# A change to a kernel

A Trainium2 kernel in Tile. Each change is traced through the code before it is run; then its result is given, and at the end why.

## The inputs

From the reference program:

~~~python
D_MODEL = 1024
BATCH = 1
SEQ = 512
DEPTH = 2
CHUNK = 64
N_MIXERS = 2
N_CONV_LAYERS = (DEPTH + 1) // 2
N_SSD_LAYERS = DEPTH // 2
N_MOD = 6
EPS = 1e-6
SC_WIDTH = 3
M_EXPAND = 2
M_D_INNER = M_EXPAND * D_MODEL
M_HEAD_DIM = 64
M_N_HEADS = M_D_INNER // M_HEAD_DIM
M_N_GROUPS = 8
M_HEADS_PER_GROUP = M_N_HEADS // M_N_GROUPS
M_D_STATE = 128
M_CONV_WIDTH = 4
M_CONV_DIM = M_D_INNER + 2 * M_N_GROUPS * M_D_STATE
M_IN_DIM = M_D_INNER + M_CONV_DIM + M_N_HEADS
SSD_CHUNK = CHUNK
D_FF = -(-8 * D_MODEL // (3 * 256)) * 256
kernel_name = "hybrid_shortconv_ssd_streaming_trunk"
_drawn_inputs = setup_inputs
def setup_inputs(seed: int = 0) -> dict:
    key = jax.random.key(seed)
    ks = jax.random.split(key, 20)
    f32 = jnp.float32
    nrm = lambda k, shape, scale: jax.random.normal(k, shape, f32) * scale
    dt_init = jnp.exp(jax.random.uniform(ks[11], (N_SSD_LAYERS, M_N_HEADS), f32,
                                         np.log(1e-3), np.log(1e-1)))
    return {
        "x": nrm(ks[0], (BATCH, SEQ, D_MODEL), 1.0),
        "c": nrm(ks[1], (BATCH, D_MODEL), 1.0),
        "ada_w": nrm(ks[2], (D_MODEL, DEPTH * N_MOD * D_MODEL), 0.5 * D_MODEL ** -0.5),
        "ada_b": nrm(ks[3], (DEPTH * N_MOD * D_MODEL,), 0.02),
        "norm_g": 1.0 + nrm(ks[4], (DEPTH, 4, D_MODEL), 0.02),
        "a_w_in": nrm(ks[5], (N_CONV_LAYERS, D_MODEL, 3 * D_MODEL), D_MODEL ** -0.5),
        "a_conv_w": nrm(ks[6], (N_CONV_LAYERS, SC_WIDTH, D_MODEL), SC_WIDTH ** -0.5),
        "a_w_out": nrm(ks[7], (N_CONV_LAYERS, D_MODEL, D_MODEL), D_MODEL ** -0.5),
        "m_w_in": nrm(ks[8], (N_SSD_LAYERS, D_MODEL, M_IN_DIM), D_MODEL ** -0.5),
        "m_conv_w": nrm(ks[9], (N_SSD_LAYERS, M_CONV_WIDTH, M_CONV_DIM), M_CONV_WIDTH ** -0.5),
        "m_conv_b": nrm(ks[10], (N_SSD_LAYERS, M_CONV_DIM), 0.02),
        "m_dt_bias": dt_init + jnp.log(-jnp.expm1(-dt_init)),
        "m_a_log": jnp.log(jax.random.uniform(ks[12], (N_SSD_LAYERS, M_N_HEADS), f32, 1.0, 16.0)),
        "m_d": 1.0 + nrm(ks[13], (N_SSD_LAYERS, M_N_HEADS), 0.1),
        "m_norm_g": 1.0 + nrm(ks[14], (N_SSD_LAYERS, M_D_INNER), 0.02),
        "m_w_out": nrm(ks[15], (N_SSD_LAYERS, M_D_INNER, D_MODEL), M_D_INNER ** -0.5),
        "f_w_in": nrm(ks[16], (DEPTH, D_MODEL, 2 * D_FF), D_MODEL ** -0.5),
        "f_w_out": nrm(ks[17], (DEPTH, D_FF, D_MODEL), D_FF ** -0.5),
    }
def setup_inputs(seed=0):
    import zlib
    import numpy as np
    out = dict(_drawn_inputs(seed))
    spreads = {}
    factors = {'norm_g': 2.715, 'm_conv_b': 8.0, 'm_d': 28.264, 'm_norm_g': 42.831}
    for name, (base, spread) in spreads.items():
        noise = np.random.default_rng([zlib.crc32(name.encode()), seed]).standard_normal(out[name].shape)
        drawn = base * np.exp(spread * noise) if base else spread * noise
        out[name] = __import__('jax').numpy.asarray(drawn.astype(out[name].dtype))
    for name, factor in factors.items():
        out[name] = (out[name] * factor).astype(out[name].dtype)
    return out
~~~

## The kernel

This version passes the check below.

~~~python
from contextlib import ExitStack
import concourse.bass as bass
import concourse.tile as tile
from concourse import mybir
from concourse.masks import make_identity, make_upper_triangular
from concourse._compat import with_exitstack
F32 = mybir.dt.float32
F32R = mybir.dt.float32r
AF = mybir.ActivationFunctionType
ALU = mybir.AluOpType
AX = mybir.AxisListType
PSUM = bass.MemoryType.PSUM
DRAM = bass.MemoryType.DRAM
P = 128
T = 512
D = 1024
KD = D // P
DFF = 2816
NF = DFF // P
DIN = 2048
NH = 32
HD = 64
NG = 8
NCH = 4
EPS = 1e-6
HALVES = (slice(0, 256), slice(256, 512))
FULL = slice(0, 512)
MUL, ADD, SUB = ALU.mult, ALU.add, ALU.subtract
@with_exitstack
def trunk_kernel(
    ctx: ExitStack,
    tc: tile.TileContext,
    x, c, ada_w, ada_b, norm_g, a_w_in, a_conv_w, a_w_out, m_w_in, m_conv_w,
    m_conv_b, m_dt_bias, m_a_log, m_d, m_norm_g, m_w_out, f_w_in, f_w_out,
    out,
):
    nc = tc.nc
    dma = nc.sync.dma_start
    act, dve, pe, pool = nc.scalar, nc.vector, nc.tensor, nc.gpsimd
    consts = ctx.enter_context(tc.tile_pool(name="consts", bufs=1))
    ps = ctx.enter_context(tc.tile_pool(name="ps", bufs=4, space=PSUM))
    dram = ctx.enter_context(tc.tile_pool(name="dram", bufs=1, space=DRAM))
    wst_p = ctx.enter_context(tc.tile_pool(name="wst", bufs=2))
    whl_p = ctx.enter_context(tc.tile_pool(name="whl", bufs=4))
    hp = ctx.enter_context(tc.tile_pool(name="hp", bufs=1))
    tmp = ctx.enter_context(tc.tile_pool(name="tmp", bufs=4))
    def mm_ps(name):
        return ps.tile([P, T], F32, tag="mm", name=name, bufs=4)
    def aux_ps(name, shape=(P, T)):
        return ps.tile(list(shape), F32, tag="aux", name=name, bufs=4)
    def t2(name):
        return tmp.tile([P, T], F32, tag="t2", name=name, bufs=4)
    ident = consts.tile([P, P], F32, name="ident")
    make_identity(nc, ident)
    ones = consts.tile([P, P], F32, name="ones")
    pool.memset(ones, 1.0)
    mask = consts.tile([P, P], F32, name="mask")
    make_upper_triangular(nc, mask)
    eps_t = consts.tile([P, 1], F32, name="eps")
    pool.memset(eps_t, EPS)
    rows1 = consts.tile([112, P], F32, name="rows1")
    rows2 = consts.tile([P, P], F32, name="rows2")
    rows3 = consts.tile([P, P], F32, name="rows3")
    dma(rows1[0:8, :], c.rearrange("b (r p) -> (b r) p", p=P))
    dma(rows1[8:72, :], norm_g.rearrange("i k (r p) -> (i k r) p", p=P))
    dma(rows1[72:96, :], a_conv_w.rearrange("i k (r p) -> (i k r) p", p=P))
    dma(rows1[96:112, :], m_norm_g.rearrange("i (r p) -> (i r) p", p=P))
    dma(rows2[0:96, :], ada_b.rearrange("(r p) -> r p", p=P))
    dma(rows2[96:128, :], m_conv_b.rearrange("i (r p) -> (i r) p", p=P))
    dma(rows3, m_conv_w.rearrange("i k (r p) -> (i k r) p", p=P))
    d16 = consts.tile([16, 2], F32, name="d16")
    dma(d16, m_d.rearrange("i (r p) -> (i r) p", p=2))
    alog = consts.tile([NH, 1], F32, name="alog")
    dma(alog, m_a_log.rearrange("i (r p) -> (i r) p", p=1))
    dtb = consts.tile([NH, 1], F32, name="dtb")
    dma(dtb, m_dt_bias.rearrange("i (r p) -> (i r) p", p=1))
    cols1 = consts.tile([P, 112], F32, name="cols1")
    cols2 = consts.tile([P, P], F32, name="cols2")
    cols3 = consts.tile([P, P], F32, name="cols3")
    for rws, cls, n in ((rows1, cols1, 112), (rows2, cols2, P), (rows3, cols3, P)):
        pt = aux_ps("ptr")
        pe.transpose(pt[:, :n], rws[:n, :], ident[:n, :n])
        dve.tensor_copy(cls, pt[:, :n])
    csil = consts.tile([P, KD], F32, name="csil")
    act.activation(csil, cols1[:, 0:8], AF.Silu)
    norm_c = cols1[:, 8:72]
    acw = cols1[:, 72:96]
    mng = cols1[:, 96:112]
    adab = cols2[:, 0:96]
    mcb = cols2[:, 96:128]
    mcw = cols3
    d_rows = consts.tile([16, 2, HD], F32, name="d_rows")
    dve.tensor_copy(d_rows, d16.unsqueeze(2).to_broadcast([16, 2, HD]))
    dcol = consts.tile([P, 16], F32, name="dcol")
    pt = aux_ps("ptd")
    pe.transpose(pt[:, :16], d_rows.rearrange("p a b -> p (a b)"), ident[:16, :16])
    dve.tensor_copy(dcol, pt[:, :16])
    mods = consts.tile([P, 96], F32, name="mods")
    acol = consts.tile([P, 32], F32, name="acol")
    gcol = consts.tile([P, 32], F32, name="gcol")
    xT = [hp.tile([P, T], F32, name=f"x{j}", tag=f"x{j}") for j in range(KD)]
    yT = [hp.tile([P, T], F32, name=f"y{j}", tag=f"y{j}") for j in range(KD)]
    def ada_finish(acc, ncol, dst):
        n = ncol // P
        pt = aux_ps("ada_ps")
        for b in range(n):
            pe.transpose(pt[:, b * P:(b + 1) * P], acc[:, b * P:(b + 1) * P], ident)
        dve.tensor_reduce(dst, pt[:, :ncol].rearrange("p (a b) -> p a b", b=P), axis=AX.X, op=ADD)
    def ada_madd(acc, w, k):
        if k == 0:
            dve.tensor_scalar(acc, w, csil[:, 0:1], None, MUL)
        else:
            dve.scalar_tensor_tensor(acc, w, csil[:, k:k + 1], acc, MUL, ADD)
    def ada_set(col0):
        acc = t2("ada_acc")
        for kh in range(2):
            st = wst_p.tile([P, 4, 512], F32, tag="wst", name="ada_st")
            dma(st, ada_w[kh * 512:(kh + 1) * 512, col0:col0 + 512].rearrange("(k p) f -> p k f", p=P))
            for k in range(4):
                ada_madd(acc, st[:, k, :], kh * 4 + k)
        q = col0 // P
        ada_finish(acc, 512, mods[:, q:q + 4])
        dve.tensor_add(mods[:, q:q + 4], mods[:, q:q + 4], adab[:, q:q + 4])
        s, r = divmod(q, 24)
        kind, j = divmod(r, 8)
        if kind == 1:
            dve.scalar_tensor_tensor(acol[:, s * 8 + j:s * 8 + j + 4], mods[:, q:q + 4], 1.0,
                                     ncol(s, 0, j, 4), ADD, MUL)
        elif kind == 2:
            dve.tensor_mul(gcol[:, s * 8 + j:s * 8 + j + 4], mods[:, q:q + 4], ncol(s, 1, j, 4))
    def ncol(s, post, j, n=1):
        i, sub = divmod(s, 2)
        o = (i * 4 + sub * 2 + post) * 8 + j
        return norm_c[:, o:o + n]
    def ada_first(j):
        acc = tmp.tile([P, 2, P], F32, tag="ada0", name="ada0", bufs=1)
        st = wst_p.tile([P, 8, 2, P], F32, tag="wst", name="ada_st0")
        for b in range(2):
            dma(st[:, :, b, :], ada_w[:, b * D + j * P:b * D + (j + 1) * P].rearrange("(k p) f -> p k f", p=P))
        for k in range(KD):
            ada_madd(acc, st[:, k], k)
        m2 = mods[:, 0:16].rearrange("p (a b) -> p a b", b=8)[:, :, j]
        ada_finish(acc.rearrange("p a b -> p (a b)"), 256, m2)
        dve.tensor_add(m2, m2, adab[:, 0:16].rearrange("p (a b) -> p a b", b=8)[:, :, j])
        dve.scalar_tensor_tensor(acol[:, j:j + 1], mods[:, 8 + j:9 + j], 1.0, ncol(0, 0, j), ADD, MUL)
    def split_w(src, dst, nk):
        act.copy(dst[:, 0, :nk, :], src)
        dve.tensor_tensor(dst[:, 1, :nk, :], src, dst[:, 0, :nk, :].bitcast(F32), SUB)
    def load_w(srcs, nk, k0, held=None):
        st = wst_p.tile([P, 8, 256], F32, tag="wst", name="wst")
        o = 0
        for m, c0, n in srcs:
            dma(st[:, :nk, o:o + n], m[k0 * P:(k0 + nk) * P, c0:c0 + n].rearrange("(k p) f -> p k f", p=P))
            o += n
        res = []
        for b in range(o // P):
            if held is None:
                w = whl_p.tile([P, 2, 8, P], F32R, tag="whl", name="whl")
                split_w(st[:, :nk, b * P:(b + 1) * P], w, nk)
                res.append((w, nk, 0))
            else:
                k = 0
                while k < nk:
                    n = min(4, nk - k)
                    w = held()
                    split_w(st[:, k:k + n, b * P:(b + 1) * P], w, n)
                    res.append((w, n, k)) if k == 0 else res.append((w, n, k))
                    k += n
        return res
    def mm3(dst, w, kk, a, sl, start, stop):
        pe.matmul(dst, w[:, 0, kk, :], a[:, 0, sl], start=start, stop=False)
        pe.matmul(dst, w[:, 0, kk, :], a[:, 1, sl], start=False, stop=False)
        pe.matmul(dst, w[:, 1, kk, :], a[:, 0, sl], start=False, stop=stop)
    def mm_chunk(pst, w, nk, acts, k0, K, sl=FULL):
        for k in range(nk):
            mm3(pst[:, sl], w, k, acts[k0 + k], sl, k0 + k == 0, k0 + k == K - 1)
    def rstd(acc, r, sl, dim):
        n = sl.stop - sl.start
        pt = aux_ps("ss")
        pe.matmul(pt[:, :n], ones, acc[:, sl], start=True, stop=True)
        act.activation(r[:, sl], pt[:, :n], AF.Sqrt, bias=eps_t, scale=1.0 / dim)
        dve.reciprocal(r[:, sl], r[:, sl])
    def acc_sq(acc, src, sl, first):
        if first:
            act.activation(acc[:, sl], src[:, sl], AF.Square)
        else:
            sq = t2("sq")
            act.activation(sq[:, sl], src[:, sl], AF.Square)
            dve.tensor_add(acc[:, sl], acc[:, sl], sq[:, sl])
    def acc_tile(name):
        return tmp.tile([P, T], F32, tag="acc", name=name, bufs=2)
    def r_tile(name):
        return tmp.tile([P, T], F32, tag="r", name=name, bufs=2)
    def h_tiles():
        return [hp.tile([P, 2, T], F32R, tag=f"h{j}", name=f"h{j}") for j in range(KD)]
    def make_h(s, j, h, r, sl):
        u = t2("u")
        a = acol[:, s * 8 + j:s * 8 + j + 1]
        q = s * 24 + j
        sh = mods[:, q:q + 1]
        dve.scalar_tensor_tensor(u[:, sl], xT[j][:, sl], a, r[:, sl], MUL, MUL)
        act.activation(h[:, 0, sl], u[:, sl], AF.Identity, bias=sh)
        dve.scalar_tensor_tensor(h[:, 1, sl], u[:, sl], sh, h[:, 0, sl].bitcast(F32), ADD, SUB)
    def residual(s, accp, r1, acc2, sl):
        rstd(accp, r1, sl, D)
        for j in range(KD):
            t = t2("t")
            dve.scalar_tensor_tensor(t[:, sl], yT[j][:, sl], gcol[:, s * 8 + j:s * 8 + j + 1], r1[:, sl], MUL, MUL)
            dve.tensor_add(xT[j][:, sl], xT[j][:, sl], t[:, sl])
            if acc2 is not None:
                acc_sq(acc2, xT[j], sl, j == 0)
    def boundary(s, accp, r1, st, sl):
        if s < 3:
            residual(s, accp, r1, st["acc2"], sl)
            rstd(st["acc2"], st["r2"], sl, D)
            for j in range(KD):
                make_h(s + 1, j, st["h"][j], st["r2"], sl)
        else:
            residual(s, accp, r1, None, sl)
            for tt in range(sl.start // P, sl.stop // P):
                for jh in range(2):
                    pt = mm_ps("po")
                    for j in range(4):
                        pe.transpose(pt[:, j * P:(j + 1) * P], xT[jh * 4 + j][:, tt * P:(tt + 1) * P], ident)
                    ot = t2("ot")
                    if jh == 0:
                        act.copy(ot, pt)
                    else:
                        dve.tensor_copy(ot, pt)
                    dma(out[0, tt * P:(tt + 1) * P, jh * 512:(jh + 1) * 512], ot)
    def out_proj(w, acts, k0, nk, part, nparts):
        for jp in range(0, KD, 2):
            ws = load_w([(w, jp * P, 256)], nk, k0) if nk <= 8 else None
            if ws is None:
                pss = [mm_ps("yp"), mm_ps("yp")]
                kk = 0
                while kk < nk:
                    n = min(8, nk - kk)
                    ws = load_w([(w, jp * P, 256)], n, k0 + kk)
                    for b in range(2):
                        mm_chunk(pss[b], ws[b][0], n, acts, kk, nk)
                    kk += n
            else:
                pss = []
                for b in range(2):
                    pst = mm_ps("yp")
                    mm_chunk(pst, ws[b][0], nk, acts, 0, nk)
                    pss.append(pst)
            for b in range(2):
                if part == 0:
                    act.copy(yT[jp + b], pss[b])
                else:
                    dve.tensor_add(yT[jp + b], pss[b], yT[jp + b])
    def evac_last(pst, j, accp, sl, add):
        if add:
            dve.tensor_add(yT[j][:, sl], pst[:, sl], yT[j][:, sl])
        else:
            act.copy(yT[j][:, sl], pst[:, sl])
        acc_sq(accp, yT[j], sl, j == 0)
    def out_proj_last(s, w, acts, k0, nk, add, held, nsplit=4):
        accp = acc_tile("accp")
        r1 = r_tile("r1")
        for jp in range(0, KD - nsplit, 2):
            ws = load_w([(w, jp * P, 256)], nk, k0)
            for b in range(2):
                pst = mm_ps("yl")
                mm_chunk(pst, ws[b][0], nk, acts, 0, nk)
                evac_last(pst, jp + b, accp, FULL, add)
        hw = []
        for jp in range(KD - nsplit, KD, 2):
            ws = load_w([(w, jp * P, 256)], nk, k0, held)
            half = len(ws) // 2
            hw += [ws[:half], ws[half:]]
        st = {}
        if s < 3:
            st = {"h": h_tiles(), "acc2": acc_tile("acc2"), "r2": r_tile("r2")}
        for hi, sl in enumerate(HALVES):
            for i, wl in enumerate(hw):
                pst = mm_ps("yl")
                for wt, n, kk in wl:
                    mm_chunk(pst, wt, n, acts, kk, nk, sl)
                evac_last(pst, KD - nsplit + i, accp, sl, add)
            boundary(s, accp, r1, st, sl)
        return st.get("h")
    def lead_in(ws, h):
        pss = [mm_ps("li") for _ in ws]
        for sl in HALVES:
            for k in range(KD):
                for pst, (wt, _, _) in zip(pss, ws):
                    mm3(pst[:, sl], wt, k, h[k], sl, k == 0, k == KD - 1)
        return pss
    def in_chunk(wt, h):
        pst = mm_ps("ip")
        mm_chunk(pst, wt[0], KD, h, 0, KD)
        return pst
    acc2 = acc_tile("acc2")
    r2 = r_tile("r2")
    h = h_tiles()
    with tc.tile_pool(name="xin", bufs=1) as xin:
        xi = [xin.tile([P, D], F32, name=f"xi{t}") for t in range(4)]
        for t in range(4):
            dma(xi[t], x[0, t * P:(t + 1) * P, :])
        for j in range(KD):
            pt = aux_ps("xtr")
            for t in range(4):
                pe.transpose(pt[:, t * P:(t + 1) * P], xi[t][:, j * P:(j + 1) * P], ident)
            if j % 2 == 0:
                dve.tensor_copy(xT[j], pt)
            else:
                act.copy(xT[j], pt)
            acc_sq(acc2, xT[j], FULL, j == 0)
        rstd(acc2, r2, FULL, D)
    ada_sets = []
    for q0 in (16, 0 + 24, 8 + 24, 16 + 24, 48, 56, 64, 72, 80, 88):
        ada_sets += [q0 * P, q0 * P + 512]
    def ada_next(n=1):
        for _ in range(n):
            if ada_sets:
                ada_set(ada_sets.pop(0))
    w_in0, w_out0 = a_w_in[0], a_w_out[0]
    wm_in, wm_out = m_w_in[0], m_w_out[0]
    with ExitStack() as ph:
        actp = ph.enter_context(tc.tile_pool(name="actp", bufs=16, reuse_waits="tile"))
        def act_tile(name):
            return actp.tile([P, 2, T], F32R, tag="a", name=name)
        def held_tile():
            w = actp.tile([P, 2, 4, P], F32R, tag="a", name="held")
            return w
        def conv_mix_cv(jc, psc, psv):
            cs = t2("c_sb")
            act.copy(cs, psc)
            cv = t2("cv")
            dve.tensor_mul(cv, psv, cs)
            u = t2("u_cv")
            act.activation(u, cv, AF.Copy, scale=acw[:, 16 + jc:17 + jc])
            dve.scalar_tensor_tensor(u[:, 1:], cv[:, :T - 1], acw[:, 8 + jc:9 + jc], u[:, 1:], MUL, ADD)
            dve.scalar_tensor_tensor(u[:, 2:], cv[:, :T - 2], acw[:, jc:jc + 1], u[:, 2:], MUL, ADD)
            return u
        def conv_mix_b(u, psb, a):
            dve.tensor_mul(u, psb, u)
            act.copy(a[:, 0, :], u)
            dve.tensor_tensor(a[:, 1, :], u, a[:, 0, :].bitcast(F32), SUB)
        acts = []
        for jp in range(0, KD, 2):
            wc = load_w([(w_in0, D + jp * P, 256)], KD, 0) if jp else None
            wv = load_w([(w_in0, 2 * D + jp * P, 256)], KD, 0) if jp else None
            if jp == 0:
                ada_first(0)
                make_h(0, 0, h[0], r2, FULL)
                wc = load_w([(w_in0, D, 256)], KD, 0)
                ada_first(1)
                make_h(0, 1, h[1], r2, FULL)
                wv = load_w([(w_in0, 2 * D, 256)], KD, 0)
                for j in range(2, KD):
                    ada_first(j)
                    make_h(0, j, h[j], r2, FULL)
                ws = wc + wv
                pss = [mm_ps("li") for _ in ws]
                for k in range(KD):
                    for pst, (wt, _, _) in zip(pss, ws):
                        mm3(pst, wt, k, h[k], FULL, k == 0, k == KD - 1)
            else:
                pss = [in_chunk(wt, h) for wt in wc + wv]
            us = [conv_mix_cv(jp + b, pss[b], pss[2 + b]) for b in range(2)]
            wb = load_w([(w_in0, jp * P, 256)], KD, 0)
            for b in range(2):
                a = act_tile(f"bu{jp + b}")
                conv_mix_b(us[b], in_chunk(wb[b], h), a)
                acts.append(a)
            ada_next(1 if jp < 4 else 2)
        h = out_proj_last(0, w_out0, acts, 0, KD, False, held_tile)
        def ffn(s, i, h, act_tile, held_tile, ada):
            w1, w2 = f_w_in[i], f_w_out[i]
            first = True
            f0 = 0
            for part, nf in enumerate((16, 6)):
                acts = []
                for fp in range(0, nf, 2):
                    f = f0 + fp
                    wg = load_w([(w1, f * P, 256)], KD, 0)
                    wu = load_w([(w1, DFF + f * P, 256)], KD, 0)
                    if first:
                        pss = lead_in(wg + wu, h)
                        first = False
                    else:
                        pss = [in_chunk(wt, h) for wt in wg + wu]
                    for b in range(2):
                        g = t2("g")
                        act.activation(g, pss[b], AF.Silu)
                        dve.tensor_mul(g, pss[2 + b], g)
                        a = act_tile(f"ff{f + b}")
                        act.copy(a[:, 0, :], g)
                        dve.tensor_tensor(a[:, 1, :], g, a[:, 0, :].bitcast(F32), SUB)
                        acts.append(a)
                    ada(1)
                if part == 0:
                    out_proj(w2, acts, 0, nf, 0, 2)
                else:
                    return out_proj_last(s, w2, acts, f0, nf, True, held_tile)
                f0 += nf
        h = ffn(1, 0, h, act_tile, held_tile, lambda n: ada_next(2))
        ada_next(20)
    with ExitStack() as ph:
        sp = ph.enter_context(tc.tile_pool(name="sp", bufs=1, reuse_waits="tile"))
        actp2 = ph.enter_context(tc.tile_pool(name="actp2", bufs=10, reuse_waits="tile"))
        def act_tile2(name):
            return actp2.tile([P, 2, T], F32R, tag="a", name=name)
        def held_tile2():
            return actp2.tile([P, 2, 4, P], F32R, tag="a", name="held2")
        cs_d = dram.tile([NH, T], F32, name="cs_d")
        ecs_d = dram.tile([NH, T], F32, name="ecs_d")
        dt_tok = consts.tile([P, NCH, NH], F32, name="dt_tok")
        cs_tok = consts.tile([P, NCH, NH], F32, name="cs_tok")
        dte_tok = consts.tile([P, NCH, NH], F32, name="dte_tok")
        dec = consts.tile([P, NH, NCH], F32, name="dec")
        def dt_chain(psd):
            d1, d2 = (sp.tile([P, 2, T], F32, name="csb", tag="csb", bufs=2) for _ in range(2))
            slots = {"A": d1[:NH, 0, :], "B": d1[:NH, 1, :], "C": d2[:NH, 0, :], "D": d2[:NH, 1, :]}
            def dtile(name, tag):
                return slots[tag]
            y = dtile("dt_y", "A")
            act.activation(y, psd[:NH, :], AF.Identity, bias=dtb)
            e = dtile("dt_e", "B")
            act.activation(e, y, AF.Abs)
            act.activation(e, e, AF.Exp, scale=-1.0)
            s = dtile("dt_s", "C")
            dve.tensor_scalar(s, e, 2.0, None, ADD)
            dve.reciprocal(s, s)
            dve.tensor_mul(s, s, e)
            z = dtile("dt_z", "B")
            dve.tensor_mul(z, s, s)
            p = dtile("dt_p", "D")
            dve.tensor_scalar(p, z, 1.0 / 15, None, MUL)
            for kq in (13, 11, 9, 7, 5, 3):
                dve.scalar_tensor_tensor(p, p, 1.0 / kq, z, ADD, MUL)
            dve.scalar_tensor_tensor(p, p, 1.0, s, ADD, MUL)
            dve.tensor_scalar(y, y, 0.0, None, ALU.max)
            dt = dtile("dt", "C")
            dve.scalar_tensor_tensor(dt, p, 2.0, y, MUL, ADD)
            aneg = consts.tile([NH, 1], F32, name="aneg")
            act.activation(aneg, alog, AF.Exp)
            dta = dtile("dta", "A")
            dve.tensor_scalar(dta, dt, aneg, -1.0, MUL, MUL)
            rs = dtile("rs", "B")
            pool.memset(rs, 1.0)
            pool.memset(rs.rearrange("p (c l) -> p c l", l=P)[:, :, 0:1], 0.0)
            cs = dtile("cs", "D")
            dve.tensor_tensor_scan(cs, rs, dta, 0.0, MUL, ADD)
            dma(cs_d, cs)
            ecs = dtile("ecs", "A")
            act.activation(ecs, cs, AF.Exp)
            dma(ecs_d, ecs)
            de = dtile("de", "B")
            for cc in range(NCH):
                act.activation(de[:, cc * P:(cc + 1) * P], cs[:, cc * P:(cc + 1) * P], AF.Exp,
                               bias=cs[:, cc * P + P - 1:cc * P + P], scale=-1.0)
            dve.tensor_mul(de, de, dt)
            for src, dst in ((dt, dt_tok), (cs, cs_tok), (de, dte_tok)):
                pt = aux_ps("tokT")
                for cc in range(NCH):
                    pe.transpose(pt[:, cc * NH:(cc + 1) * NH], src[:, cc * P:(cc + 1) * P], ident[:NH, :NH])
                dve.tensor_copy(dst.rearrange("p a b -> p (a b)"), pt[:, :P])
            for cc in range(NCH):
                dma(dec[:, :, cc], ecs_d[:, cc * P + P - 1].partition_broadcast(P))
        wdt = whl_p.tile([P, 2, 8, P], F32R, tag="whl", name="wdt")
        dst_ = wst_p.tile([P, 8, P], F32, tag="wst", name="wst_dt")
        dve.memset(dst_, 0.0)
        dma(dst_[:, :, 0:NH], wm_in[:, 6144:6176].rearrange("(k p) f -> p k f", p=P))
        split_w(dst_, wdt, KD)
        def conv4(pst, cidx, dst):
            u = t2("cu")
            w = [mcw[:, k * 32 + cidx:k * 32 + cidx + 1] for k in range(4)]
            act.activation(u, pst, AF.Identity, bias=mcb[:, cidx:cidx + 1], scale=w[3])
            for sft in (1, 2, 3):
                dve.scalar_tensor_tensor(u[:, sft:], pst[:, :T - sft], w[3 - sft], u[:, sft:], MUL, ADD)
            act.activation(dst, u, AF.Silu)
        def st1(name, bufs=1, shape=(P, T)):
            return sp.tile(list(shape), F32, name=name, tag=name, bufs=bufs)
        acts = []
        for g in range(NG):
            xs = [st1(f"xs{q}", 2) for q in range(2)]
            bt, ct = st1("bt", 2), st1("ct", 2)
            wx = load_w([(wm_in, DIN + g * 256, 256)], KD, 0)
            wbc = load_w([(wm_in, 2 * DIN + g * P, P), (wm_in, 2 * DIN + D + g * P, P)], KD, 0)
            if g == 0:
                psd, psx0, psx1, psb = lead_in([(wdt, KD, 0)] + wx + wbc[:1], h)
                dt_chain(psd)
                conv4(psx0, 0, xs[0])
                conv4(psx1, 1, xs[1])
                conv4(psb, 16, bt)
            else:
                conv4(in_chunk(wx[0], h), 2 * g, xs[0])
                conv4(in_chunk(wx[1], h), 2 * g + 1, xs[1])
                conv4(in_chunk(wbc[0], h), 16 + g, bt)
            conv4(in_chunk(wbc[1], h), 24 + g, ct)
            wz = load_w([(wm_in, g * 256, 256)], KD, 0)
            zs = [st1(f"zs{q}", 1) for q in range(2)]
            for q in range(2):
                act.activation(zs[q], in_chunk(wz[q], h), AF.Silu)
            xdt = st1("xdt", 1, (P, NCH, 256))
            xw = st1("xw", 1, (P, NCH - 1, 256))
            for c2 in range(2):
                pt = aux_ps("xtok", (P, 2, 256))
                for cc in range(2):
                    for q in range(2):
                        pe.transpose(pt[:, cc, q * P:(q + 1) * P],
                                     xs[q][:, (2 * c2 + cc) * P:(2 * c2 + cc + 1) * P], ident)
                p4 = pt.rearrange("p c (r d) -> p c r d", d=HD)
                def tb(tok, c0, n):
                    return tok[:, c0:c0 + n, 4 * g:4 * g + 4].unsqueeze(3).to_broadcast([P, n, 4, HD])
                dve.tensor_tensor(xdt[:, 2 * c2:2 * c2 + 2].rearrange("p c (r d) -> p c r d", d=HD),
                                  p4, tb(dt_tok, 2 * c2, 2), MUL)
                n = 2 if c2 == 0 else 1
                dve.tensor_tensor(xw[:, 2 * c2:2 * c2 + n].rearrange("p c (r d) -> p c r d", d=HD),
                                  p4[:, :n], tb(dte_tok, 2 * c2, n), MUL)
            btok = st1("btok", 1, (P, NCH - 1, P))
            pt = aux_ps("btokp", (P, NCH, P))
            for cc in range(NCH - 1):
                pe.transpose(pt[:, cc, :], bt[:, cc * P:(cc + 1) * P], ident)
            act.copy(btok, pt[:, :NCH - 1, :])
            cbm = st1("cbm", 1, (P, NCH, P))
            pt = aux_ps("cb", (P, NCH, P))
            for cc in range(NCH):
                sl = slice(cc * P, (cc + 1) * P)
                pe.matmul(pt[:, cc, :], bt[:, sl], ct[:, sl], start=True, stop=True)
            dve.tensor_tensor(cbm, pt, mask.unsqueeze(1).to_broadcast([P, NCH, P]), MUL)
            prev = st1("prev", 1, (P, NCH - 1, 256))
            ps01 = aux_ps("st01", (P, 2, 256))
            for cc in range(2):
                pe.matmul(ps01[:, cc, :], btok[:, cc, :], xw[:, cc, :], start=True, stop=True)
            ps2 = aux_ps("st2", (P, 2, 256))
            pe.matmul(ps2[:, 0, :], btok[:, 2, :], xw[:, 2, :], start=True, stop=True)
            act.copy(prev[:, 0, :], ps01[:, 0, :])
            def hv(ap):
                return ap.rearrange("p (r d) -> p r d", d=HD)
            for cc, src in ((1, ps01[:, 1, :]), (2, ps2[:, 0, :])):
                dve.tensor_tensor(hv(prev[:, cc, :]), hv(prev[:, cc - 1, :]),
                                  dec[:, 4 * g:4 * g + 4, cc].unsqueeze(2).to_broadcast([P, 4, HD]), MUL)
                dve.tensor_add(prev[:, cc, :], prev[:, cc, :], src)
            accg = acc_tile("accg")
            rg = r_tile("rg")
            yz = []
            for q in range(2):
                e = st1("csb", 2, (P, 2, T))
                dma(e, cs_d[4 * g + 2 * q:4 * g + 2 * q + 2, :].partition_broadcast(P))
                ecs = st1("ecsb", 2)
                for hh in range(2):
                    dma(ecs[hh * HD:(hh + 1) * HD, :], ecs_d[4 * g + 2 * q + hh, :].partition_broadcast(HD))
                for hh in range(2):
                    hd = 4 * g + 2 * q + hh
                    for cc in range(NCH):
                        sl = slice(cc * P, (cc + 1) * P)
                        dve.tensor_scalar(e[:, hh, sl], e[:, hh, sl], cs_tok[:, cc, hd:hd + 1], 0.0,
                                          SUB, ALU.min)
                act.activation(e, e, AF.Exp)
                dve.tensor_tensor(e, e, cbm.rearrange("p a b -> p (a b)").unsqueeze(1).to_broadcast([P, 2, T]), MUL)
                pyo = aux_ps("yo")
                for cc in range(1, NCH):
                    sl = slice(cc * P, (cc + 1) * P)
                    pe.matmul(pyo[:, sl], prev[:, cc - 1, q * P:(q + 1) * P], ct[:, sl], start=True, stop=True)
                pyd = aux_ps("yd")
                for cc in range(NCH):
                    sl = slice(cc * P, (cc + 1) * P)
                    for hh in range(2):
                        pe.matmul(pyd[hh * HD:(hh + 1) * HD, sl],
                                  xdt[:, cc, (2 * q + hh) * HD:(2 * q + hh + 1) * HD], e[:, hh, sl],
                                  start=True, stop=True)
                y0 = xs[q]
                y1 = t2("y1")
                dve.tensor_mul(y1[:, P:], pyo[:, P:], ecs[:, P:])
                dve.scalar_tensor_tensor(y0, xs[q], dcol[:, 2 * g + q:2 * g + q + 1], pyd, MUL, ADD)
                dve.tensor_add(y0[:, P:], y0[:, P:], y1[:, P:])
                dve.tensor_mul(y0, y0, zs[q])
                acc_sq(accg, y0, FULL, q == 0)
                yz.append(y0)
            rstd(accg, rg, FULL, 256)
            for q in range(2):
                a = act_tile2(f"yn{2 * g + q}")
                dve.scalar_tensor_tensor(yz[q], yz[q], mng[:, 2 * g + q:2 * g + q + 1], rg, MUL, MUL)
                act.copy(a[:, 0, :], yz[q])
                dve.tensor_tensor(a[:, 1, :], yz[q], a[:, 0, :].bitcast(F32), SUB)
                acts.append(a)
            if g == 3:
                out_proj(wm_out, acts[0:6], 0, 6, 0, 3)
        out_proj(wm_out, acts[6:12], 6, 6, 1, 3)
        h = out_proj_last(2, wm_out, acts[12:16], 12, 4, True, held_tile2)
    with ExitStack() as ph:
        actp3 = ph.enter_context(tc.tile_pool(name="actp3", bufs=16, reuse_waits="tile"))
        ffn(3, 1, h, lambda n: actp3.tile([P, 2, T], F32R, tag="a", name=n),
            lambda: actp3.tile([P, 2, 4, P], F32R, tag="a", name="held3"), lambda n: None)
_INS = ['x', 'c', 'ada_w', 'ada_b', 'norm_g', 'a_w_in', 'a_conv_w', 'a_w_out', 'm_w_in', 'm_conv_w',
        'm_conv_b', 'm_dt_bias', 'm_a_log', 'm_d', 'm_norm_g', 'm_w_out', 'f_w_in', 'f_w_out']
_OUTS = [((1, 512, 1024), 'float32')]
def kernel(**inputs):
    import numpy as _np
    import concourse.bacc as _bacc
    import concourse.tile as _tile
    from concourse import mybir as _mybir
    from concourse.bass_utils import run_bass_kernel_spmd as _run
    nc = _bacc.Bacc("TRN2", target_bir_lowering=False, num_devices=1, dynamic_dma_scratch_size=1024)
    arrays, args = {}, []
    for name in _INS:
        a = _np.ascontiguousarray(inputs[name])
        arrays[f"in_{name}_dram"] = a
        args.append(nc.dram_tensor(f"in_{name}_dram", a.shape, _mybir.dt.from_np(a.dtype), kind="ExternalInput").ap())
    for i, (shape, dtype) in enumerate(_OUTS):
        dt = _mybir.dt.from_np(_np.dtype(dtype))
        args.append(nc.dram_tensor(f"out_{i}_dram", shape, dt, kind="ExternalOutput").ap())
    with _tile.TileContext(nc) as tc:
        trunk_kernel(tc, *args)
    r = _run(nc, [arrays], core_ids=[0])
    got = tuple(r.results[0][f"out_{i}_dram"] for i in range(len(_OUTS)))
    return got[0]
~~~

## The check

Each version is built for the chip and then run in the instruction-level simulator with its race detector on. The run must end, and the outputs must be finite and agree with the reference within bounds. A version can fail by a data race, a semaphore race, a deadlock, NaN or inf, wrong values, a read of memory that it has not written, or a refusal by the build. The simulator fills memory that was never written with NaN and refuses most reads of bytes that still belong to an earlier tile. Tile gives a tile its slot at its first write; tiles of one tag take their slots in the order in which the code first writes them, while other ready work may be reordered; a deadlock over slots is found when the kernel is built.

## Change 1, to the kernel above

~~~diff
--- before.py
+++ after.py
@@ -111,13 +111,14 @@
             dve.tensor_scalar(acc, w, csil[:, 0:1], None, MUL)
         else:
             dve.scalar_tensor_tensor(acc, w, csil[:, k:k + 1], acc, MUL, ADD)
+    ada_p = []
     def ada_set(col0):
-        acc = t2("ada_acc")
-        for kh in range(2):
-            st = wst_p.tile([P, 4, 512], F32, tag="wst", name="ada_st")
-            dma(st, ada_w[kh * 512:(kh + 1) * 512, col0:col0 + 512].rearrange("(k p) f -> p k f", p=P))
-            for k in range(4):
-                ada_madd(acc, st[:, k, :], kh * 4 + k)
+        acc = ada_p[0].tile([P, 512], F32, tag="acc", name="ada_acc", bufs=2)
+        for kh in range(4):
+            st = ada_p[0].tile([P, 2, 512], F32, tag="ada", name="ada_st")
+            dma(st, ada_w[kh * 256:(kh + 1) * 256, col0:col0 + 512].rearrange("(k p) f -> p k f", p=P))
+            for k in range(2):
+                ada_madd(acc, st[:, k, :], kh * 2 + k)
         q = col0 // P
         ada_finish(acc, 512, mods[:, q:q + 4])
         dve.tensor_add(mods[:, q:q + 4], mods[:, q:q + 4], adab[:, q:q + 4])
@@ -133,12 +134,14 @@
         o = (i * 4 + sub * 2 + post) * 8 + j
         return norm_c[:, o:o + n]
     def ada_first(j):
-        acc = tmp.tile([P, 2, P], F32, tag="ada0", name="ada0", bufs=1)
-        st = wst_p.tile([P, 8, 2, P], F32, tag="wst", name="ada_st0")
-        for b in range(2):
-            dma(st[:, :, b, :], ada_w[:, b * D + j * P:b * D + (j + 1) * P].rearrange("(k p) f -> p k f", p=P))
-        for k in range(KD):
-            ada_madd(acc, st[:, k], k)
+        acc = ada_p[0].tile([P, 2, P], F32, tag="acc", name="ada0", bufs=2)
+        for kh in range(2):
+            st = ada_p[0].tile([P, 4, 2, P], F32, tag="ada", name="ada_st0")
+            for b in range(2):
+                dma(st[:, :, b, :], ada_w[kh * 512:(kh + 1) * 512, b * D + j * P:b * D + (j + 1) * P]
+                    .rearrange("(k p) f -> p k f", p=P))
+            for k in range(4):
+                ada_madd(acc, st[:, k], kh * 4 + k)
         m2 = mods[:, 0:16].rearrange("p (a b) -> p a b", b=8)[:, :, j]
         ada_finish(acc.rearrange("p a b -> p (a b)"), 256, m2)
         dve.tensor_add(m2, m2, adab[:, 0:16].rearrange("p (a b) -> p a b", b=8)[:, :, j])
@@ -320,6 +323,7 @@
     w_in0, w_out0 = a_w_in[0], a_w_out[0]
     wm_in, wm_out = m_w_in[0], m_w_out[0]
     with ExitStack() as ph:
+        ada_p.append(ph.enter_context(tc.tile_pool(name="adap", bufs=4, reuse_waits="tile")))
         actp = ph.enter_context(tc.tile_pool(name="actp", bufs=16, reuse_waits="tile"))
         def act_tile(name):
             return actp.tile([P, 2, T], F32R, tag="a", name=name)
~~~

### Trace

1. The diff, hunk by hunk.
 - Hunk 1 adds a Python list `ada_p` and rewrites `ada_set`. `acc` leaves tag "t2" of `tmp` for tag "acc" of `ada_p[0]` (bufs=2, 2048 bytes). The staging tile leaves tag "wst" for tag "ada", shape [P, 2, 512], with four trips instead of two.
 - Hunk 2 rewrites `ada_first`. `acc` leaves `tmp` tag "ada0" for the same "acc" tag. Staging becomes [P, 4, 2, P] in tag "ada", with two trips of four k blocks.
 - Hunk 3 opens pool "adap" (bufs=4, `reuse_waits="tile"`) in the first `ExitStack`, before `actp`.
 PSUM tags and explicit semaphores are untouched.

2. Is the list filled before its first use? `ada_p[0]` is evaluated only inside `ada_set` and `ada_first`. The first call is `ada_first(0)` in the jp == 0 trip, after `ada_p.append(...)`. Defining the functions earlier reads nothing. Closed.

3. Is the pool used after its `ExitStack` ends? `ada_sets` has 10 × 2 = 20 entries. The conv loop calls `ada_next(1 if jp < 4 else 2)` at jp 0, 2, 4, 6, which pops 1 + 1 + 2 + 2 = 6. The first `ffn` has 8 + 3 = 11 trips, each popping up to 2, so the other 14 go there in seven trips. `ada_next(20)` then finds an empty list, still inside the with. The second `ffn` gets `lambda n: None`, and the SSD phase calls no ada function. No allocation follows the pool's exit.

4. `ada_set` row arithmetic. The source is `ada_w[kh * 256:(kh + 1) * 256, col0:col0 + 512]`, rearranged with p = 128, giving [128, 2, 512], which equals the tile.
 - kh=0: rows 0–255, k=0,1, `kh * 2 + k` = 0, 1.
 - kh=2: rows 512–767, indices 4, 5.
 - kh=3: rows 768–1023, indices 6, 7.
 Row block (kh·2+k)·128 meets `csil[:, kh*2+k]`, whose column r holds c at r·128+p. All eight blocks appear once. Index 0 appears only at kh=0, k=0, where `ada_madd` writes `acc` with `tensor_scalar` rather than reading it. So no unwritten `acc` is read.

5. `ada_first` arithmetic. The source rows are kh·512 to kh·512+511 and the columns b·D + j·128 onward, 128 wide. The rearranged shape is [128, 4, 128], and `st[:, :, b, :]` is [128, 4, 128]. The two DMAs, b=0 and b=1, fill the whole tile. `st[:, k]` is [128, 2, 128], like `acc`.
 - kh=0 uses indices 0–3.
 - kh=1 uses 4–7, whose rows start at 512.
 - For j=7, b=1 the columns are 1920–2047, inside the 12288 columns of `ada_w`.
 `acc.rearrange("p a b -> p (a b)")` gives the 256 columns that `ada_finish` transposes in two blocks. Closed by the shapes.

6. Do the two shapes in one tag fit? In "ada", 2·512·4 = 4096 bytes and 4·2·128·4 = 4096 bytes. In "acc", 512·4 = 2048 and 256·4 = 1024, so slots are 2048. The tag "acc" in `tmp` belongs to another pool, so its two slots are not shared with `accp` or `acc2`.

7. Space per partition.
 - `consts`: 13 tiles of 512 bytes = 6656. With cols1 448, mods 384, acol and gcol 256, dcol 64, and six small tiles at 32 each = 192, this makes 8000.
 - `wst` 2 × 8192 = 16384. `whl` 4 × 8192 = 32768.
 - `hp`: x 16384, y 16384, h 32768, together 65536.
 - `tmp`: t2 8192, acc 4096, r 4096, together 16384, with "ada0" gone (1024 before).
 The base is now 139072.
 - First phase: actp 16 × 4096 = 65536, adap 2·2048 + 4·4096 = 20480. The total is 225088.
 The page figure of about 208 KiB (212992) after a 16 KiB scratch would refuse this, so it has to be resolved. The kernel sets `dynamic_dma_scratch_size=1024`. The passing version's SSD phase has `sp` = 8192 (csb) + 8192 (xs) + 8192 (bt, ct) + 4096 (zs) + 4096 (xdt) + 3072 (xw) + 1536 (btok) + 2048 (cbm) + 3072 (prev) + 4096 (ecsb) = 46592, and `actp2` = 40960. With the old base 140096 that is 227648, and it built. The new first phase is 2560 bytes below that proven peak, whatever the small-tile padding. The SSD phase itself falls to 226624. The Trainium skill's SBUF page gives 224 KiB, or 229376, active, which agrees with a small scratch. Closed by 225088 < 227648.

8. Slots under "ada". One `ada_set` first-writes four tiles, so it fills four slots. The next set's first DMA needs the slot whose two readers are `ada_madd` 0 and 1 of the previous set. Those need only DMA data, `csil` and an `acc` slot. `acc` lives from the first madd to the last transpose of the same call. Its third user waits for the transposes of the first, which need one "aux" bank, and that bank is freed by the `tensor_reduce` that follows. No tile of either tag is held across calls, so no later-coded write is needed to free an earlier slot. No cycle.

9. Do the shared tags that lost members still advance? "t2" loses `ada_acc` and "wst" loses both ada tiles. In the conv loop, where `us` holds two t2 slots, `ada_acc` no longer claims one. "wst" still has `load_w` at [P, 8, 256] and `wst_dt` at [P, 8, P], so its slot stays 8192 bytes. Removing claimants shortens the waits and adds none.

10. Address reuse. "xin" (16384 bytes) is closed before "adap" opens, so adap may lie on the `xi` tiles. Can an ada DMA overwrite `xi` before the transposes read it? Tile makes a release per tile, depending on all its accessors, and a later tile on those bytes waits for it. `reuse_waits="tile"` is only a granularity of that wait; its exact code is not printed. The `xi` readers are PE transposes into "aux", drained by copies to `xT`, none of which depends on an ada tile, so the wait ends. At the other end, `sp` lies on former adap bytes. The last ada reader is in the first `ffn`, ahead in program order, and the same tracking covers it.

11. Ordering of the two DMAs into one `st`. They write disjoint b slices, and the madds read `st[:, k]`, covering both. The Trainium skill's DMA page says two DMAs on one queue are not ordered at completion. Each madd must come after both, and Tile emits the waits from its RAW tracking on the tile. The next same-slot DMA waits on the DVE reads through the release.

12. Are the values ready for their consumers? `make_h(0, j, ...)` still follows `ada_first(j)`. The first boundary reads gcol 0–7 (q 16–23), acol 8–15 (q 32–39) and mods 24–31. The six sets popped in the conv loop cover exactly q 16–39. Accumulation order over k is unchanged, so the sums are the same. Closed.

13. Weighing. The riskiest new access is the ada DMA into bytes recently held by `xi`, closed by Tile's per-tile release, with no back edge from the `xi` readers. The next is space, closed at 225088 against a proven 227648. No fault was found, so the forecast is that this version builds and agrees with the reference.

Verdict before the run: it passes the check (chance of passing: 90 in 100).

### Result

The version passed the check.

## Why change 1 passed

A near version was refused by the build:

~~~text
ValueError: Not enough space for pool "actp2" with 40 kb per partition, max_allocated=0 in MemoryType.SB. There was 39.53125 kb per partition left
  Pool allocated at kernel.py:409
  line 614, in kernel: trunk_kernel(tc, *args)
~~~

From that version to this one:

~~~diff
--- before.py
+++ after.py
@@ -114,5 +114,5 @@
     ada_p = []
     def ada_set(col0):
-        acc = tmp.tile([P, 512], F32, tag="ada", name="ada_acc", bufs=1)
+        acc = ada_p[0].tile([P, 512], F32, tag="acc", name="ada_acc", bufs=2)
         for kh in range(4):
             st = ada_p[0].tile([P, 2, 512], F32, tag="ada", name="ada_st")
@@ -135,5 +135,5 @@
         return norm_c[:, o:o + n]
     def ada_first(j):
-        acc = tmp.tile([P, 2, P], F32, tag="ada", name="ada0", bufs=1)
+        acc = ada_p[0].tile([P, 2, P], F32, tag="acc", name="ada0", bufs=2)
         for kh in range(2):
             st = ada_p[0].tile([P, 4, 2, P], F32, tag="ada", name="ada_st0")
~~~

The change could most easily have broken on SBUF space, and the peak that decides it is the SSD phase, not the phase that gains the new pool. There `sp` takes 46592 bytes and `actp2` takes 40960, on top of the pools that live for the whole kernel.

In the near version `acc` is `tmp.tile(..., tag="ada", ..., bufs=1)`. `tmp` stays open to the end, so 2048 bytes are still held when `actp2` opens. The message gives 39.53125 KiB left, or 40480 bytes, against 40960 wanted: 480 bytes short.

In this version both accumulators come from `ada_p[0]`, entered in the first `ExitStack`, and their bytes go back before `sp` and `actp2` open. That returns 2048 bytes, so 42528 are left and `actp2` fits with 1568 to spare. The kernel before the change held only 1024 bytes for "ada0" in `tmp`, which leaves 41504, a margin of 544.

The two "acc" slots move the cost into the first phase, whose total is 225088. The message implies a limit of 141120 + 46592 + 40480 = 228192, so 3104 bytes remain there. The rule comes from the message: a pool must fit in the space that the open pools leave.

The trace in hindsight. The forecast was right. Step 7 decided it: it noted that "ada0" had gone from `tmp` and put the first phase at 225088 and the SSD phase at 226624. Both sums recount correctly from the shapes, and the near version's message confirms the scale by implying a limit of 228192. Step 3's call counts and the row arithmetic of steps 4 and 5 also hold.

Step 10 rested on unprinted placement, that "adap" may lie on the `xi` bytes, and on unprinted code behind `reuse_waits="tile"`. The pass settles that reuse there raised no race in the simulator and that the slots of step 8 do not deadlock at the build. A chip run was not run.

To carry over. When a scratch tile moves between a pool that lives for the whole kernel and one scoped to a phase, add up in bytes every phase that the longer-lived pool overlaps, as well as the phase that uses the tile.
